# A change to a kernel

A Trainium2 kernel in Tile for eight cores. Each change is traced through the code before it is run; then its result is given, and at the end why.

## The inputs

From the reference program:

~~~python
D_MODEL = 1024
BATCH = 1
SEQ = 128
DEPTH = 2
DEC_BATCH = 1
DEC_SEQ = 512
PAST_LEN = 128
GRID_W = 64
POOL_WINDOWS = (2, 4, 8, 16)
POOL_GROUPS = 4
POOL_CH = D_MODEL // 16
POOL_WIDTH = POOL_GROUPS * POOL_CH
FNET_HEADS = 4
FNET_CH = D_MODEL // 16
FNET_WIDTH = FNET_HEADS * FNET_CH
ATTN_HEADS = 4
QK_DIM = D_MODEL // 16
V_DIM = 2 * QK_DIM
Q_WIDTH = ATTN_HEADS * 2 * QK_DIM
ATTN_WIDTH = ATTN_HEADS * V_DIM
IN_WIDTH = POOL_WIDTH + FNET_WIDTH + 2 * Q_WIDTH + ATTN_WIDTH
MIX_WIDTH = POOL_WIDTH + FNET_WIDTH + ATTN_WIDTH
IN_SPLITS = (POOL_WIDTH, POOL_WIDTH + FNET_WIDTH, POOL_WIDTH + FNET_WIDTH + Q_WIDTH, POOL_WIDTH + FNET_WIDTH + 2 * Q_WIDTH)
D_FF = 2816
N_MOD = 9
ROPE_BASE = 10000.0
ROPE_AXIS_DIM = QK_DIM // 2
Q_BLOCK = 128
ATTN_SCALE = QK_DIM ** -0.5
EPS = 1e-6
kernel_name = 'hybrid_pool_fourier_diffattn_prefix_step'
_drawn_inputs = setup_float32
def setup_float32(seed: int = 0) -> dict:
    key = jax.random.key(0)
    ks = jax.random.split(key, 25)
    def nrm(i, shape, s):
        return jax.random.normal(ks[i], shape, jnp.float32) * s
    return {
        'x_prompt': nrm(0, (BATCH, SEQ, D_MODEL), 1.0),
        'x_sample': nrm(1, (DEC_BATCH, DEC_SEQ, D_MODEL), 1.0),
        'cache_k': nrm(2, (DEC_BATCH, DEPTH, PAST_LEN, ATTN_HEADS, 2 * QK_DIM), 1.0),
        'cache_v': nrm(3, (DEC_BATCH, DEPTH, PAST_LEN, ATTN_HEADS, V_DIM), 1.0),
        'c': nrm(4, (DEC_BATCH, D_MODEL), 1.0),
        'c_ctx': nrm(5, (D_MODEL,), 1.0),
        'norm_g': 1.0 + nrm(6, (DEPTH, 3, D_MODEL), 0.1),
        'ada_w': nrm(7, (DEPTH, D_MODEL, N_MOD * D_MODEL), 0.5 * D_MODEL ** -0.5),
        'ada_b': nrm(8, (DEPTH, N_MOD * D_MODEL), 0.02),
        'ffn1_wi': nrm(9, (DEPTH, D_MODEL, 2 * D_FF), D_MODEL ** -0.5),
        'ffn1_wo': nrm(10, (DEPTH, D_FF, D_MODEL), D_FF ** -0.5),
        'ffn2_wi': nrm(11, (DEPTH, D_MODEL, 2 * D_FF), D_MODEL ** -0.5),
        'ffn2_wo': nrm(12, (DEPTH, D_FF, D_MODEL), D_FF ** -0.5),
        'w_in': nrm(13, (DEPTH, D_MODEL, IN_WIDTH), D_MODEL ** -0.5),
        'w_out': nrm(14, (DEPTH, MIX_WIDTH, D_MODEL), MIX_WIDTH ** -0.5),
        'q_norm_g': 1.0 + nrm(15, (DEPTH, QK_DIM), 0.1),
        'k_norm_g': 1.0 + nrm(16, (DEPTH, QK_DIM), 0.1),
        'lam_q1': nrm(17, (DEPTH, QK_DIM), 0.1),
        'lam_k1': nrm(18, (DEPTH, QK_DIM), 0.1),
        'lam_q2': nrm(19, (DEPTH, QK_DIM), 0.1),
        'lam_k2': nrm(20, (DEPTH, QK_DIM), 0.1),
        'attn_out_g': 1.0 + nrm(21, (DEPTH, V_DIM), 0.1),
        'pool_w': nrm(22, (DEPTH, POOL_GROUPS, POOL_CH, POOL_CH), POOL_CH ** -0.5),
        'pool_scale': 1.0 + nrm(23, (DEPTH, POOL_WIDTH), 0.1),
        'fnet_w': nrm(24, (DEPTH, FNET_HEADS, FNET_CH, FNET_CH), FNET_CH ** -0.5),
    }
def setup_float32(seed=0):
    import zlib
    import numpy as np
    out = dict(_drawn_inputs(seed))
    spreads = {}
    factors = {'q_norm_g': 5.733,
     'lam_q1': 8.0,
     'lam_k1': 7.757,
     'lam_q2': 2.868,
     'lam_k2': 8.0,
     'attn_out_g': 2.683,
     'pool_scale': 2.994}
    for name, (base, spread) in spreads.items():
        noise = np.random.default_rng([zlib.crc32(name.encode()), seed]).standard_normal(out[name].shape)
        drawn = base * np.exp(spread * noise) if base else spread * noise
        out[name] = jnp.asarray(drawn.astype(out[name].dtype))
    for name, factor in factors.items():
        out[name] = (out[name] * factor).astype(out[name].dtype)
    return out
def setup_inputs():
    return {k: jnp.asarray(v).astype(jnp.bfloat16) for k, v in setup_float32(0).items()}
~~~

## The kernel

This version passes the check below. Parts that the changes do not touch are left out, as marked.

~~~python
import math
import numpy as np
import ml_dtypes
import concourse.bass as bass
from concourse import mybir
from concourse.kernels.custom_comms.mesh import tile_mesh_allgather_device, tile_mesh_alltoall_device
BF = mybir.dt.bfloat16
F32 = mybir.dt.float32
ALU = mybir.AluOpType
ACTF = mybir.ActivationFunctionType
AX = mybir.AxisListType
GROUPS = [list(range(8))]
ALL = ("core_a", "core_b", "hbm")
D = 1024
FF = 2816
FC = FF // 8
EPS = 1e-6
SCALE = 64 ** -0.5
LAM_INIT = [0.8 - 0.6 * math.exp(-0.3 * l) for l in range(2)]
P_, S0, S1 = 0, 1, 2
STREAMS = [(512, 128, 1, 0), (0, 256, 2, 1), (256, 256, 2, 1)]
FT = [(0, 128), (128, 128), (256, 96)]
ADA = [(0, 16), (16, 48), (48, 72)]
# ... lines 24 to 37 left out
def _bf(a):
    return np.ascontiguousarray(np.asarray(a, dtype=np.float32).astype(ml_dtypes.bfloat16))
def _tables():
# ... lines 41 to 46 left out
    cos = np.tile(np.cos(ang), (2, 1))
    sin = np.tile(np.sin(ang), (2, 1))
# ... lines 49 to 54 left out
    def pool(L, w):
        i = np.arange(L)
        lo, hi = np.clip(i - w // 2, 0, L), np.clip(i + w // 2, 0, L)
        m = np.zeros((L, L))
        for a in range(L):
            m[a, lo[a]:hi[a]] = 1.0 / (hi[a] - lo[a])
        return m - np.eye(L)
    def dft(L):
        a = 2 * np.pi * (np.outer(np.arange(L), np.arange(L)) % L) / L
        return np.cos(a) / math.sqrt(L), np.sin(a) / math.sqrt(L)
# ... lines 65 to 69 left out
        for L in (512, 128):
# ... lines 71 to 95 left out
def kernel(tc, ins, outs):
    nc = tc.nc
    V, S, P, T, SY = nc.vector, nc.scalar, nc.gpsimd, nc.tensor, nc.sync
    con = {k: nc.inline_tensor(v, name="tab_" + k) for k, v in _tables().items()}
    pid = nc.partition_id()
    ET = mybir.EngineType
    from contextlib import ExitStack
    with ExitStack() as es:
# ... lines 104 to 106 left out
        py = es.enter_context(tc.psum_pool(name="py", bufs=2))
        pm = es.enter_context(tc.psum_pool(name="pm", bufs=2))
        es.enter_context(tc.manual_schedule(engines={ET.PE, ET.Activation, ET.DVE, ET.SP, ET.Pool}))
        def wt(shape, name, dt=BF):
            return wp.tile(shape, dt, name=name)
        def at(shape, name, dt=BF, bufs=None):
            return ap.tile(shape, dt, name=name) if bufs is None else ap.tile(shape, dt, name=name, bufs=bufs)
        def zt():
            return pz.tile([128, 2, 512], F32, name="zt")
        def yt(shape=(128, 512), dt=F32):
            return py.tile(list(shape), dt, name="yt")
        def mt(shape=(128, 512), dt=F32):
            return pm.tile(list(shape), dt, name="mt")
        def bcast(dst, src, pattern, stream):
            tile_mesh_allgather_device(tc, dst, src, pattern, replica_groups=GROUPS, stream=stream)
        last = [None]
        def mm(*a, **k):
            last[0] = T.matmul(*a, **k)
        def spin(k, ps=None):
            ps = mt() if ps is None else ps
            for _ in range(k):
                T.matmul(ps[:], junk[:, 0:128], junk[:], start=True, stop=True)
        def small_load(out, in_):
            S.dma_start(out=out, in_=in_)
        def load(out, in_, gate=None):
            d = SY.dma_start(out=out, in_=in_)
            g = last[0] if gate is None else gate
            if g is not None and gate is not False:
                tc.add_manual_dep(d.ins, g.ins.name,
                                  mybir.DependencyInfo(mybir.DependencyClass.Sync, mybir.DependencyReason.DATA),
                                  reason="load order")
# ... lines 138 to 146 left out
        def load_ada(l, g, gate=None):
            a, b = ADA[g]
            adas[l][g] = wp.tile([128, (b - a) * 128], BF, name=f"ada{g}")
            load(adas[l][g][:], ins["ada_w"][l, :, a * 128:b * 128], gate)
# ... lines 151 to 161 left out
        wi, wo = {}, {}
        def load_wi(l, which, j, gate=None):
            if j == 0:
                wi[l, which] = wt([128, 8, 2, FC], f"wi{which}")
            src = ins[f"ffn{which}_wi"]
            load(wi[l, which][:, :, j, :], src[l, :, bass.ds(pid * FC + j * FF, FC)].rearrange("(k p) f -> p k f", p=128),
                 gate)
        def load_wo(l, which, gate=None):
            o = wt([128, 3, D], f"wo{which}")
            so = ins[f"ffn{which}_wo"]
            load(o[:, 0:2, :], so[l, 0:256, :].rearrange("(k p) f -> p k f", p=128), gate)
            load(o[0:96, 2, :], so[l, 256:352, :], gate)
            wo[l, which] = o
# ... lines 175 to 185 left out
        adrc = {}
        def ada_mm(l, g):
            a, b = ADA[g]
            n = (b - a) * 2
            ps = mt((128, n))
            for i in range(b - a):
                mm(ps[:, 2 * i:2 * i + 2], adas[l][g][:, i * 128:(i + 1) * 128], cond[:], start=True, stop=True)
            part = at([128, n], f"adpart{g}", F32, bufs=1)
            r = V.tensor_copy(part[:], ps[:])
            rc = at([128, 8, n], f"adrecv{g}", F32, bufs=1)
            bcast(rc[:], part[:], "R p f -> S p R f", "ada")
            adrc[l, g] = rc
            return r
        def ada_post(l, g):
            a, b = ADA[g]
            rc = adrc[l, g]
            mv = mods[l][:, a:b, :]
            r = V.tensor_reduce(mv.rearrange("p g c -> p (g c)"), rc[:].rearrange("p r f -> p f r"), axis=AX.X, op=ALU.add)
            V.tensor_tensor(mv, mv, adab[l][:, a:b].unsqueeze(2).to_broadcast([128, b - a, 2]), op=ALU.add)
            m0, m1 = a // 8, b // 8
            V.tensor_copy(ownm[l][:, m0:m1, :].unsqueeze(2),
                          mv.rearrange("p (m k) c -> p m k c", k=8)[:, :, bass.ds(pid, 1), :])
            for s in range(3):
                if m0 <= 3 * s + 1 < m1:
                    V.scalar_tensor_tensor(gmod[l][:, s, :], ownm[l][:, 3 * s + 1, :], 1.0,
                                           vec[:, 3 * l + s:3 * l + s + 1].to_broadcast([128, 2]), op0=ALU.add, op1=ALU.mult)
                if s != 1 and m0 <= 3 * s + 2 < m1:
                    V.tensor_scalar(ownm[l][:, 3 * s + 2, :], ownm[l][:, 3 * s + 2, :], 0.5, None, op0=ALU.mult)
            return r
        xT = wt([128, 640], "xT", F32)
        HO = [2, 0, 0]
        hT = [wt([128, 8, HO[i] + n + 2 * t], f"hT{i}") for i, (_, n, t, _c) in enumerate(STREAMS)]
        yrecv = [wt([128, 8, n], f"yrecv{i}") for i, (_, n, t, _c) in enumerate(STREAMS)]
        msgs, sqs = [None] * 3, [None] * 3
        def norm_sq(ci):
            c0, n, t, c = STREAMS[ci]
            msgs[ci] = at([128, n + 2 * t], f"msg{ci}", bufs=1)
            sqs[ci] = at([128, n], f"sq{ci}", bufs=1)
            S.activation(sqs[ci][:], xT[:, c0:c0 + n], ACTF.Square)
        def norm_msg(l, s, ci):
            c0, n, t, c = STREAMS[ci]
            return V.tensor_scalar(msgs[ci][:, 0:n], xT[:, c0:c0 + n], gmod[l][:, s, c:c + 1], None, op0=ALU.mult)
        def norm_ss(ci):
            c0, n, t, c = STREAMS[ci]
            ps = mt((128, t))
            for i in range(t):
                mm(ps[:, i:i + 1], sqs[ci][:, i * 128:(i + 1) * 128], ones[:], start=True, stop=True)
            hl = msgs[ci][:, n:n + 2 * t].rearrange("p (t j) -> p t j", j=2)
            V.tensor_copy(hl[:, :, 0], ps[:])
            V.tensor_tensor(hl[:, :, 1], ps[:], hl[:, :, 0], op=ALU.subtract)
        def norm_send(l, s, ci):
            if ci == P_:
                V.tensor_copy(hT[P_][:, :, 0:2], mods[l][:, 24 * s:24 * s + 8, :])
            bcast(hT[ci][:, :, HO[ci]:], msgs[ci][:], "R p f -> S p R f", f"h{ci}")
        def norm_a(l, s, ci):
            norm_sq(ci)
            norm_msg(l, s, ci)
        def norm_b(l, s, ci):
            norm_ss(ci)
            norm_send(l, s, ci)
        def newton(out, x, shape):
            I32 = mybir.dt.int32
            sh, a = at(shape, "nw_s", I32), at(shape, "nw_a", F32)
            V.tensor_scalar(sh[:], x[:].bitcast(I32), 1, None, op0=ALU.logical_shift_right)
            V.tensor_scalar(out[:].bitcast(I32), sh[:], -1, 0x5F3759DF, op0=ALU.mult, op1=ALU.add)
            for _ in range(2):
                V.scalar_tensor_tensor(a[:], out[:], -0.5, out[:], op0=ALU.mult, op1=ALU.mult)
                V.tensor_tensor(a[:], a[:], x[:], op=ALU.mult)
                V.scalar_tensor_tensor(out[:], a[:], 1.5, out[:], op0=ALU.add, op1=ALU.mult)
        def rstd_a(ci, dve=False, mix=False):
            _, n, t, _c = STREAMS[ci]
            ss = at([128, t], f"ss{ci}", F32)
            V.tensor_reduce(ss[:], hT[ci][:, :, HO[ci] + n:].rearrange("p r (t j) -> p t r j", j=2), axis=AX.XY,
                                op=ALU.add)
            V.tensor_scalar(ss[:], ss[:], 1.0 / D, EPS, op0=ALU.mult, op1=ALU.add)
            rb = at([128, t], f"rb{ci}")
            rs = at([128, t], f"rs{ci}", F32)
            if dve:
                newton(rs, ss, [128, t])
                V.tensor_copy(rb[:], rs[:])
            else:
                P.tensor_tensor(rb[:], ss[:], neghalf[:, 0:t], op=ALU.pow)
                if mix:
                    P.tensor_tensor(rs[:], ss[:], neghalf[:, 0:t], op=ALU.pow)
            return rs, rb
        def rstd_b(ci, rb, width):
            _, n, t, _c = STREAMS[ci]
            ps = mt((128, n))
            for i in range(t):
                mm(ps[:, i * 128:(i + 1) * 128], rb[:, i:i + 1].to_broadcast([128, 128]), ident[:], start=True, stop=True)
            rT = at([128, width], f"rT{ci}", bufs=1)
            S.activation(rT[:, 0:n], ps[:], ACTF.Copy)
            return rT
        cbs = {}
        def ffn(l, s, ci, first=False):
# ... lines 281 to 283 left out
            h = hT[ci]
            pr = ci == P_
            off = HO[ci]
            if pr:
                cbs[l, s] = wt([128, 3, 2, 2], f"cb{which}", F32)
            cb = cbs[l, s]
            _, rb = rstd_a(ci, first)
            rT = None
            gs, pend = [], []
            def wi_mm(z, j, f):
                f0, fm = FT[f]
                for k in range(8):
                    mm(z[0:fm, j, 0:off + n], w[:, k, j, f0:f0 + fm], h[:, k, 0:off + n], start=k == 0, stop=k == 7)
            def consume(f, z):
                f0, fm = FT[f]
                if pr:
                    V.tensor_copy(cb[0:fm, f, :, :], z[0:fm, :, 0:2])
                tt = at([128, 2, n], f"tt{ci}", bufs=3 if pr else 2)
                V.tensor_tensor(tt[0:fm], z[0:fm, :, off:off + n], rT[0:fm, 0:n].unsqueeze(1).to_broadcast([fm, 2, n]),
                                op=ALU.mult)
                g = at([128, n], f"g{ci}_{f}", bufs=1)
                sl = at([128, n], f"sl{ci}", bufs=3 if pr else 2)
                S.activation(sl[0:fm], tt[0:fm, 0, :], ACTF.Silu, bias=cb[0:fm, f, 0, c:c + 1])
                def gate():
                    V.scalar_tensor_tensor(g[0:fm], tt[0:fm, 1, :], cb[0:fm, f, 1, c:c + 1], sl[0:fm], op0=ALU.add,
                                           op1=ALU.mult)
                gs.append(g)
                pend.append(gate)
            if pr:
                for f in range(3):
                    z = yt()[:, 0:260].rearrange("p (j f) -> p j f", j=2)
                    for j in range(2):
                        wi_mm(z, j, f)
                    if f == 1:
                        rT = rstd_b(ci, rb, n)
                        consume(0, prev)
                        consume(1, z)
# ... lines 321 to 327 left out
            else:
                for f in range(3):
                    z = zt()
                    wi_mm(z, 0, f)
                    yield
                    wi_mm(z, 1, f)
                    if f == 0:
                        rT = rstd_b(ci, rb, n)
                    else:
                        pend[f - 1]()
# ... lines 338 to 342 left out
            snd = ap.tile([128, 8, n], BF, name=f"snd{ci}", tag=f"snd{ci}", bufs=1)
            nd = 512 // n
            banks = [yt()[:], yt()[:]]
            if not pr:
                zy = zt()
                banks += [zy[:, 0, :], zy[:, 1, :]]
            def yb(b, f):
                f0, fm = FT[f]
                for i in range(nd):
                    d = b * nd + i
                    mm(banks[b][:, i * n:(i + 1) * n], wo[l, which][0:fm, f, d * 128:(d + 1) * 128], gs[f][0:fm, :],
                       start=f == 0 and i == 0, stop=f == 2 and i == nd - 1)
            for b in range(len(banks)):
                yb(b, 0)
            if pr:
                yield
            for b in range(len(banks)):
                yb(b, 1)
            yield
            sv = [snd[:, b * nd:(b + 1) * nd, :].rearrange("p d f -> p (d f)") for b in range(len(banks))]
            if not pr:
                yb(2, 2)
                yb(3, 2)
                S.activation(snd[:, 4:8, :].rearrange("p d f -> p (d f)"), zy[:].rearrange("p a b -> p (a b)"), ACTF.Copy)
            yb(0, 2)
            S.activation(sv[0], banks[0], ACTF.Copy)
            yb(1, 2)
            V.tensor_copy(sv[1], banks[1])
# ... lines 371 to 373 left out
        def residual(l, s, ci, y):
            c0, n, t, c = STREAMS[ci]
            dst = fin[ci][:] if l == 1 and s == 2 else xT[:, c0:c0 + n]
            V.scalar_tensor_tensor(dst, y, ownm[l][:, 3 * s + 2, c:c + 1], xT[:, c0:c0 + n], op0=ALU.mult, op1=ALU.add)
        def recv(l, s, ci):
            c0, n, t, c = STREAMS[ci]
            r = yrecv[ci]
            i = V.tensor_tensor(r[:, 0:4, :], r[:, 0:4, :], r[:, 4:8, :], op=ALU.add)
            V.tensor_tensor(r[:, 0:2, :], r[:, 0:2, :], r[:, 2:4, :], op=ALU.add)
            u1 = at([128, n], f"u1_{ci}", F32, bufs=1)
            V.tensor_tensor(u1[:], r[:, 0, :], r[:, 1, :], op=ALU.add)
            residual(l, s, ci, u1[:])
            return i
        def final(ci):
            c0, n, t, c = STREAMS[ci]
            tm = at([128, t, 128], f"tm{ci}", bufs=1)
            ps = mt((128, t, 128), BF)
            for i in range(t):
                T.transpose(ps[:, i, :], fin[ci][:, i * 128:(i + 1) * 128], ident[:])
            V.tensor_copy(tm[:], ps[:])
            full = ap.tile([128, t, 8, 128], BF, name=f"full{ci}", tag=f"snd{ci}", bufs=1)
            bcast(full[:], tm[:], "R p t f -> S p t R f", f"h{ci}")
            fv = full[:].rearrange("p t r f -> p t (r f)")
            if ci == P_:
                SY.dma_start(out=outs[0][0, :, :], in_=fv[:, 0, :])
            else:
                SY.dma_start(out=outs[1][0, c0:c0 + n, :].rearrange("(t p) f -> p t f", p=128), in_=fv)
        wqk, wvu, wuo, woo, kraw, vraw, polw, fnew, pscl = {}, {}, {}, {}, {}, {}, {}, {}, {}
        def load_win(l):
            a = wt([128, 8, 2, 128], "wqk_")
            b = wt([128, 8, 192], "wvu_")
            win = ins["w_in"]
            def cols(first, n, scale, sh=0):
                base = ((pid >> 1) & 3) * scale + first if sh else pid * scale + first
                return win[l, :, bass.ds(base, n)].rearrange("(k p) f -> p k f", p=128)
            load(a[:, :, 1, :], cols(1024, 128, 128, 1))
            load(a[:, :, 0, :], cols(512, 128, 128, 1))
            load(b[:, :, 0:128], cols(1536, 128, 128, 1))
            load(b[:, :, 128:192], cols(0, 64, 64))
            wqk[l], wvu[l] = a, b
        def load_small(l):
            kraw[l] = wt([128, 128], "kraw_")
            vraw[l] = wt([128, 128], "vraw_")
            small_load(kraw[l][:], ins["cache_k"][0, l, :, 0, :])
            small_load(vraw[l][:], ins["cache_v"][0, l, :, 0, :])
            polw[l] = wt([64, 64], "polw_")
            fnew[l] = wt([64, 64], "fnew_")
            pscl[l] = wt([64, 1], "pscl_")
            small_load(polw[l][:], ins["pool_w"][l, bass.ds(pid & 3, 1), :, :].rearrange("o c d -> (o c) d"))
            small_load(fnew[l][:], ins["fnet_w"][l, bass.ds(pid & 3, 1), :, :].rearrange("o c d -> (o c) d"))
            small_load(pscl[l][:], ins["pool_scale"][l, bass.ds((pid & 3) * 64, 64)].rearrange("(p o) -> p o", o=1))
        def load_wout(l):
            u = wt([64, 8, 128], "wuo_")
            o = wt([128, 4, 128], "woo_")
            load(u[:], ins["w_out"][l, 0:512, :].rearrange("(k p) f -> p k f", p=64))
            load(o[:], ins["w_out"][l, 512:1024, :].rearrange("(k p) f -> p k f", p=128))
            wuo[l], woo[l] = u, o
# ... lines 431 to 436 left out
        def own(name):
            c = con[name]
            if len(c.shape) == 3:
                return c[bass.ds(pid, 1), :, :].rearrange("o p f -> (o p) f")
            return c[bass.ds(pid, 1), :, :, :].rearrange("o p t f -> (o p) t f")
        def load_tabs():
            small_load(rotT[:], con["rotT"][:, :])
            small_load(blk[:], con["blk"][:, :])
            small_load(ac[:], own("ac"))
            small_load(mask[:], own("mask"))
            small_load(sel[:], own("sel"))
            small_load(small[:], own("small"))
        def load_lam():
            for j, nm in enumerate(("lam_q1", "lam_k1", "lam_q2", "lam_k2")):
                small_load(lamv[:, j, :, :], ins[nm][:, :].partition_broadcast(128))
        lp = wt([128, 2, 2, 64], "lp", F32)
        lame = wt([128, 2, 2], "lame", F32)
        neglam = wt([128, 2], "neglam", F32)
        def prep_lam_a():
            for j in range(2):
                V.tensor_tensor(lp[:, j, :, :], lamv[:, 2 * j, :, :], lamv[:, 2 * j + 1, :, :], op=ALU.mult)
            V.tensor_reduce(lame[:], lp[:], axis=AX.X, op=ALU.add)
        def prep_lam_b():
            S.activation(lame[:], lame[:], ACTF.Exp)
            for l in range(2):
                V.scalar_tensor_tensor(neglam[:, l:l + 1], lame[:, 1, l:l + 1], -LAM_INIT[l], lame[:, 0, l:l + 1],
                                       op0=ALU.add, op1=ALU.subtract)
        coskq = wt([128, 2, 384], "coskq")
        sinkq = wt([128, 2, 384], "sinkq")
        half = pid & 1
        def prep_sin():
            for ci in range(2):
                S.activation(sinkq[:, ci, 0:256], sinT[:, ci * 256:ci * 256 + 256], ACTF.Copy)
                S.activation(sinkq[:, ci, 256:384], sinT[:, bass.ds(half * 128 + ci * 256, 128)], ACTF.Copy)
        mixc = {}
        def prep_mix(l):
            kT = wt([128, 640], "kT_")
            vv = wt([128, 5, 192], "vv_")
# ... lines 475 to 481 left out
            V.scalar_tensor_tensor(wsel[:], fnew[l][:], mask[:, 1:2], wsel[:], op0=ALU.mult, op1=ALU.add)
            sc = wt([64, 1], "sc_", F32)
            V.scalar_tensor_tensor(sc[:], pscl[l][:], mask[:, 0:1], mask[:, 1:2], op0=ALU.mult, op1=ALU.add)
            sbf = wt([128, 8, 2], "sbf_")
            V.tensor_copy(sbf[:], mods[l][:, 24:32, :])
            rk, rq = wt([128, 128], "rk_"), wt([128, 128], "rq_")
            S.activation(rk[:], rotT[:], ACTF.Copy, scale=kg)
            S.activation(rq[:], rotT[:], ACTF.Copy, scale=qg[:])
            S.activation(vv[:, 0, 0:128], vraw[l][:], ACTF.Copy)
            mixc[l] = dict(kT=kT, vv=vv, qg=qg, kg=kg, rk=rk, rq=rq, og=og, sc=sc, wsel=wsel, sbf=sbf)
        def prep_mix_pe(l):
            mc = mixc[l]
            tp = mt((128, 128), BF)
            T.transpose(tp[:], kraw[l][:], ident[:])
            S.activation(mc["kT"][:, 0:128], tp[:], ACTF.Copy)
            ps = mt((128, 64))
            mm(ps[:], ac[:], mc["wsel"][:], start=True, stop=True)
            mc["ast"] = wt([128, 64], "ast_")
            S.activation(mc["ast"][:], ps[:], ACTF.Copy)
        def prep_cos(l):
            mc = mixc[l]
            for ci in range(2):
                S.activation(coskq[:, ci, 0:256], cosT[:, ci * 256:ci * 256 + 256], ACTF.Copy, scale=mc["kg"])
                S.activation(coskq[:, ci, 256:384], cosT[:, bass.ds(half * 128 + ci * 256, 128)], ACTF.Copy,
                             scale=mc["qg"][:])
        def prep_cvu(l):
            cvu = wt([128, 2, 192], "cvu_", F32)
            ps = mt((128, 2, 192))
            for c in range(2):
                for k in range(8):
                    mm(ps[:, c, :], mixc[l]["sbf"][:, k, c:c + 1].to_broadcast([128, 128]), wvu[l][:, k, :], start=k == 0,
                       stop=k == 7)
            S.activation(cvu[:], ps[:], ACTF.Copy)
            mixc[l]["cvu"] = cvu
        qTs = {}
        def mix_in(l, ci):
            c0, n, t, c = STREAMS[ci]
            mc = mixc[l]
            h = hT[ci]
            pr = ci == P_
            off = HO[ci]
            rs, rb = rstd_a(ci, mix=True)
            if pr:
                mc["cb"] = wt([128, 2, 2], "cbm_", F32)
                mc["kP"] = wt([128, 128], "kP_")
                mc["vP"] = wt([128, 192], "vP_")
                mc["q"] = wt([128, 320], "q_")
            cb = mc["cb"]
            nq = 128
            if not pr:
                hq = ap.tile([128, 8, 128], BF, name="hq", tag=f"snd{ci}", bufs=1)
                V.tensor_copy(hq[:], h[:, :, bass.ds(half * 128, 128)])
            yield
            z = yt()
            zk = z[:, 0:off + n]
            zq = z[:, off + n:2 * off + n + nq]
            for k in range(8):
                mm(zk, wqk[l][:, k, 1, :], h[:, k, 0:off + n], start=k == 0, stop=k == 7)
            for k in range(8):
                mm(zq, wqk[l][:, k, 0, :], h[:, k, 0:off + n] if pr else hq[:, k, :], start=k == 0, stop=k == 7)
            w = n + nq
            rT = rstd_b(ci, rb, w)
            V.tensor_copy(rT[:, n:w], rT[:, 0:n] if pr else rT[:, bass.ds(half * 128, 128)])
            if pr:
                zv = z[:, 0:260].rearrange("p (j f) -> p j f", j=2)
                V.tensor_copy(cb[:], zv[:, :, 0:2])
            tq = at([128, w], "hn_t", F32)
            if pr:
                V.tensor_tensor(tq[:].rearrange("p (j f) -> p j f", j=2), zv[:, :, 2:130],
                                rT[:].rearrange("p (j f) -> p j f", j=2), op=ALU.mult)
            else:
                V.tensor_tensor(tq[:], z[:, 0:w], rT[:], op=ALU.mult)
            sq = at([128, w], "hn_sq")
            S.activation(sq[:, 0:n], tq[:, 0:n], ACTF.Square, bias=cb[:, 0, c:c + 1])
            S.activation(sq[:, n:w], tq[:, n:w], ACTF.Square, bias=cb[:, 1, c:c + 1])
            yield
            z2 = yt((128, t, 192))
# ... lines 559 to 563 left out
            for i in range(nt):
                mm(ps[:, i, :], sq[:, i * 128:(i + 1) * 128], blk[:], start=True, stop=True)
            ms = at([128, nt, 2], "hn_ms", F32)
            V.tensor_scalar(ms[:], ps[:], 1.0 / 64, EPS, op0=ALU.mult, op1=ALU.add)
            rr = at([128, nt, 2], "hn_rr")
            P.tensor_tensor(rr[:], ms[:], neghalf[:, 0:2 * nt].rearrange("p (a b) -> p a b", b=2), op=ALU.pow)
            for i in range(t):
                dst = mc["vP"][:] if pr else mc["vv"][:, 1 + (ci - 1) * 2 + i, :]
                V.scalar_tensor_tensor(dst, z2[:, i, :], rs[:, i:i + 1], mc["cvu"][:, c, :], op0=ALU.mult, op1=ALU.add)
            yield
            px = mt((128, w))
            for i in range(nt):
                for a in range(2):
                    mm(px[a * 64:a * 64 + 64, i * 128:(i + 1) * 128], rr[:, i, a:a + 1].to_broadcast([128, 64]), ident[:],
                       start=True, stop=True)
            qn = at([128, w], "hn_qn")
            V.scalar_tensor_tensor(qn[:, 0:n], tq[:, 0:n], cb[:, 0, c:c + 1], px[:, 0:n], op0=ALU.add, op1=ALU.mult)
            V.scalar_tensor_tensor(qn[:, n:w], tq[:, n:w], cb[:, 1, c:c + 1], px[:, n:w], op0=ALU.add, op1=ALU.mult)
            if pr:
                V.tensor_scalar(mc["kP"][:], qn[:, 0:n], mc["kg"], None, op0=ALU.mult)
                V.tensor_scalar(mc["q"][:, 256:320], qn[:, bass.ds(half * 64 + 128, 64)], mc["qg"][:], None, op0=ALU.mult)
# ... lines 585 to 587 left out
            rp = mt((128, w))
            mm(rp[:, 0:n], mc["rk"][:], qn[:, 0:n], start=True, stop=True)
            mm(rp[:, n:w], mc["rq"][:], qn[:, n:w], start=True, stop=True)
            m1 = at([128, w], "hn_m1", bufs=1)
            V.tensor_tensor(m1[:], qn[:], coskq[:, ci - 1, :], op=ALU.mult)
            m2 = at([128, w], "hn_m2", bufs=1)
            V.tensor_tensor(m2[:], rp[:], sinkq[:, ci - 1, :], op=ALU.mult)
            k0 = 128 + (ci - 1) * 256
            V.tensor_tensor(mc["kT"][:, k0:k0 + 256], m1[:, 0:n], m2[:, 0:n], op=ALU.add)
            q0 = (ci - 1) * 128
            V.tensor_tensor(mc["q"][:, q0:q0 + 128], m1[:, n:w], m2[:, n:w], op=ALU.add)
            yield
        urecv = wt([64, 8, 640], "urecv")
        orecv = wt([128, 8, 320], "orecv")
        def umix(l, pr):
            mc = mixc[l]
            n = 128 if pr else 512
            ps = yt()
            for j in range(2):
                if pr:
                    mm(ps[j * 64:j * 64 + 64, 0:128], mc["vP"][:, 128:192], small[:, j * 128:(j + 1) * 128], start=True,
                       stop=True)
                else:
                    for i in range(4):
                        mm(ps[j * 64:j * 64 + 64, :], mc["vv"][:, 1 + i, 128:192], big[:, i, j * 512:(j + 1) * 512],
                           start=i == 0, stop=i == 3)
            st = at([128, n], f"ust{n}", bufs=1)
            S.activation(st[:], ps[:, 0:n], ACTF.Copy)
            yield
            ps = yt()
            mm(ps[0:64, 0:n], mc["ast"][:], st[:], start=True, stop=True)
            um = at([64, n], f"um{n}", bufs=1)
            S.activation(um[:], ps[0:64, 0:n], ACTF.Copy, scale=mc["sc"][:])
            bcast(urecv[:, :, 512:640] if pr else urecv[:, :, 0:512], um[:], "R p f -> S p R f", "mu")
            yield
        def attend(l, q0, m, pr):
            mc = mixc[l]
            kT, q = mc["kP"] if pr else mc["kT"], mc["q"]
            nk = 128 if pr else 640
            nt = nk // 128
            tag = "p" if pr else "s"
            prs, sums = [], at([128, 2], f"sums{tag}", F32)
            for c in range(2):
                if pr:
                    zp = zt() if c == 0 else zp
                    sc = zp[:, c, :]
                else:
                    sc = zt()[:].rearrange("p a b -> p (a b)")
                for a in range(0, nk, 512):
                    b = min(a + 512, nk)
                    mm(sc[0:m, a:b], q[c * 64:c * 64 + 64, q0:q0 + m], kT[c * 64:c * 64 + 64, a:b], start=True, stop=True)
                mx = at([128, 1], f"mx{tag}{c}", F32)
                V.tensor_reduce(mx[0:m], sc[0:m, 0:nk], axis=AX.X, op=ALU.max, negate=True)
                pb = at([128, nk], f"pr{tag}{c}")
                S.activation(pb[0:m], sc[0:m, 0:nk], ACTF.Exp, bias=mx[0:m], accum_out=sums[0:m, c:c + 1])
                prs.append(pb)
                yield
            k = at([128, 1], f"kf{tag}", F32)
            V.reciprocal(k[0:m], sums[0:m, 1:2])
            V.scalar_tensor_tensor(k[0:m], k[0:m], neglam[0:m, l:l + 1], sums[0:m, 0:1], op0=ALU.mult, op1=ALU.mult)
            dg = at([128, 2, 128], f"dg{tag}")
            kd = at([128, 128], f"kd{tag}", F32, bufs=1)
            V.tensor_scalar(kd[0:m, 0:m], ident[0:m, 0:m], k[0:m], None, op0=ALU.mult)
            V.tensor_copy(dg[0:m, 0, 0:m], kd[0:m, 0:m])
            V.tensor_tensor(dg[0:m, 1, 0:m], kd[0:m, 0:m], dg[0:m, 0, 0:m], op=ALU.subtract)
            s2 = at([128, 1], f"s2{tag}", F32)
            V.scalar_tensor_tensor(s2[0:m], sums[0:m, 0:1], EPS, sums[0:m, 0:1], op0=ALU.mult, op1=ALU.mult)
            yield
            wps = zt()[:].rearrange("p a b -> p (a b)")
            for i in range(nt):
                for j in range(3):
                    mm(wps[:, i * m:(i + 1) * m], prs[min(j, 1)][0:m, i * 128:(i + 1) * 128],
                       ident[0:m, 0:m] if j == 0 else dg[0:m, j - 1, 0:m], start=j == 0, stop=j == 2)
            wT = at([128, nt * m], f"wT{tag}")
            if q0 == 0:
                V.tensor_copy(wT[:], wps[:, 0:nt * m])
            else:
                S.activation(wT[:], wps[:, 0:nt * m], ACTF.Copy)
            yield
            po = yt()
            for i in range(nt):
                v = mc["vP"][:, 0:128] if pr else mc["vv"][:, i, 0:128]
                mm(po[0:m, 0:128], wT[:, i * m:(i + 1) * m], v, start=i == 0, stop=i == nt - 1)
            osq = at([128, 128], f"osq{tag}")
            ss = at([128, 1], f"oss{tag}", F32)
            S.activation(osq[0:m], po[0:m, 0:128], ACTF.Square, accum_out=ss[0:m])
            yield
            V.scalar_tensor_tensor(ss[0:m], ss[0:m], 1.0 / 128, s2[0:m], op0=ALU.mult, op1=ALU.add)
# ... lines 676 to 685 left out
            yield
        def newcache(l):
            mc = mixc[l]
            tp = mt((128, 128), BF)
            T.transpose(tp[:], mc["kP"][:], ident[:])
            kv = at([128, 128], "kv", bufs=1)
            V.tensor_scalar(kv[:], tp[:], sel[:, 0:1], None, op0=ALU.mult)
            V.scalar_tensor_tensor(kv[:], mc["vP"][:, 0:128], sel[:, 1:2], kv[:], op0=ALU.mult, op1=ALU.add)
            kr = wt([128, 8, 128], f"kvrecv{l}")
            bcast(kr[:], kv[:], "R p f -> S p R f", "kv")
            return kr
        def store_cache(l, kr):
            v = kr[:].rearrange("p (h s) f -> p h s f", s=2)
            SY.dma_start(out=outs[2][0, l, :, :, :], in_=v[:, :, 0, :])
            SY.dma_start(out=outs[3][0, l, :, :, :], in_=v[:, :, 1, :])
        def mix_out(l, ci):
            c0, n, t, c = STREAMS[ci]
            y = yt()
            for r in range(8):
                mm(y[:, 0:n], wuo[l][:, r, :], urecv[:, r, c0:c0 + n], start=r == 0, stop=False)
            yield
            q0 = {P_: 256, S0: 0, S1: 128}[ci]
            for h in range(4):
                mm(y[:, 0:n].rearrange("p (s j) -> p s j", s=2), woo[l][:, h, :], orecv[:, 2 * h:2 * h + 2, q0:q0 + n // 2],
                   start=False, stop=h == 3)
            residual(l, 1, ci, y[:, 0:n])
            yield
        def drive(gen, hooks):
            for i, _ in enumerate(gen):
                for f in hooks.get(i, ()):
                    f()
        def nx(g):
            return lambda: next(g, None)
        def L(f, *a):
            return lambda: f(*a)
        def run(g):
            for _ in g:
                pass
        def xpose(t):
            tp = mt((128, 128), BF)
            T.transpose(tp[:], xs_raw[:, t, :] if t < 4 else xp_raw[:], ident[:])
            V.tensor_copy(xT[:, t * 128:(t + 1) * 128], tp[:])
        xpose(4)
        tp = mt((128, 6), BF)
        T.transpose(tp[:], vec_raw[0:6, :], ident[0:6, 0:6])
        V.tensor_copy(vec[:, 0:6], tp[:])
        tp = mt((128, 72), BF)
        T.transpose(tp[:], adab_raw[0][:], ident[0:72, 0:72])
        V.tensor_copy(adab[0][:], tp[:])
        norm_sq(P_)
        g0 = ada_mm(0, 0)
        load_wi(0, 1, 0, g0)
        norm_ss(P_)
        for t in range(4):
            xpose(t)
        norm_sq(S0)
        norm_sq(S1)
        ada_post(0, 0)
        g1 = norm_msg(0, 0, P_)
        norm_send(0, 0, P_)
        load_wi(0, 1, 1, g1)
        norm_msg(0, 0, S0)
        norm_ss(S0)
        norm_send(0, 0, S0)
        norm_msg(0, 0, S1)
        norm_ss(S1)
        norm_send(0, 0, S1)
        def load_vecs():
            for j, nm in enumerate(("q_norm_g", "k_norm_g")):
                for hlf in range(2):
                    small_load(vec_raw[6 + 2 * j:8 + 2 * j, hlf * 64:hlf * 64 + 64], ins[nm][:, :])
            small_load(vec_raw[10:12, :], ins["attn_out_g"][:, :])
            small_load(adab_raw[1][:], ins["ada_b"][1, :].rearrange("(g p) -> g p", p=128))
        def prep_vec():
            tp = mt((128, 12), BF)
            T.transpose(tp[:], vec_raw[:], ident[0:12, 0:12])
            V.tensor_copy(vec[:, 6:12], tp[:, 6:12])
            tp = mt((128, 72), BF)
            T.transpose(tp[:], adab_raw[1][:], ident[0:72, 0:72])
            V.tensor_copy(adab[1][:], tp[:])
        def load_rope():
            load(cosT[:], con["cos"][:, :])
            load(sinT[:], con["sin"][:, :])
        def load_big():
            load(big[:], own("big"))
        def table(func):
            S.activation(warm[:], warm[:], func)
        spin(4)
        f0 = ffn(0, 0, P_, True)
        next(f0)
        load_wo(0, 1)
        next(f0)
        load_ada(0, 1)
        next(f0)
        load_vecs()
        load_tabs()
        run(f0)
        drive(ffn(0, 0, S0), {
            0: [L(ada_mm, 0, 1), L(load_win, 0), L(load_small, 0)],
            2: [L(ada_post, 0, 1)],
            3: [L(recv, 0, 0, P_), L(norm_a, 0, 1, P_), load_rope],
            5: [L(norm_b, 0, 1, P_), prep_vec, L(load_ada, 0, 2)],
            6: [L(prep_mix, 0)],
            7: [],
        })
        for l in range(2):
            mp = mix_in(l, P_)
            up = umix(l, True)
            m0 = mix_in(l, S0)
            apn = attend(l, 256, 64, True)
            hooks = {
                0: [nx(mp)],
                1: [L(recv, l, 0, S0), L(norm_a, l, 1, S0)],
                2: [nx(mp)],
                3: [],
                4: [L(norm_b, l, 1, S0), nx(mp)],
                5: [nx(mp), nx(up)],
                6: [nx(m0)],
                7: [nx(up)],
            }
            if l == 0:
                hooks[0] += [L(prep_mix_pe, 0), load_big]
                hooks[1] += [L(prep_cvu, 0), load_lam]
                hooks[2] += [L(load_wi, 0, 2, 0), prep_sin]
                hooks[3] += [L(ada_mm, 0, 2)]
                hooks[4] += [L(load_wi, 0, 2, 1)]
                hooks[5] += [L(ada_post, 0, 2)]
                hooks[6] += [prep_lam_a, L(load_wout, 0), L(load_ada, 1, 0)]
            drive(ffn(l, 0, S1), hooks)
            if l == 0:
                prep_lam_b()
            else:
                table(ACTF.Exp)
            next(apn)
            next(apn)
            next(m0)
            if l == 0:
                prep_cos(0)
            next(apn)
            next(m0)
            r = recv(l, 0, S1)
            if l == 0:
                load_wo(0, 2, r)
            norm_a(l, 1, S1)
            next(apn)
            next(m0)
            norm_b(l, 1, S1)
            next(apn)
            next(m0)
            next(apn)
            kr = newcache(l)
            if l == 0:
                load_wi(1, 1, 0)
            next(apn)
            if l == 0:
                ada_mm(1, 0)
            table(ACTF.Silu)
            m1 = mix_in(l, S1)
            next(m1)
            next(m1)
            mo = mix_out(l, P_)
            next(mo)
            next(mo)
            norm_a(l, 2, P_)
            next(m1)
            us = umix(l, False)
            next(us)
            norm_b(l, 2, P_)
            next(m1)
            next(us)
            if l == 0:
                ada_post(1, 0)
                load_wi(1, 1, 1)
            next(m1)
            fp = ffn(l, 2, P_)
            next(fp)
            next(fp)
            a0, a1 = attend(l, 0, 128, False), attend(l, 128, 128, False)
            next(a0)
            next(a0)
            next(fp)
            table(ACTF.Exp)
            next(a1)
            next(a0)
            next(fp)
            next(a1)
            next(fp)
            next(a0)
            run(fp)
            if l == 0:
                load_wo(1, 1)
            next(a0)
            next(a1)
            next(a0)
            next(a1)
            next(a0)
            next(a1)
            next(a1)
            x0, x1 = mix_out(l, S0), mix_out(l, S1)
            next(x0)
            next(a1)
            table(ACTF.Silu)
            next(x0)
            norm_a(l, 2, S0)
            next(x1)
            norm_b(l, 2, S0)
            recv(l, 2, P_)
            if l == 0:
                norm_a(1, 0, P_)
            next(x1)
            norm_a(l, 2, S1)
            spin(2)
            norm_b(l, 2, S1)
            if l == 0:
                norm_b(1, 0, P_)
            else:
                final(P_)
            store_cache(l, kr)
            spin(4)
            if l == 0:
                drive(ffn(0, 2, S0), {
                    0: [L(load_ada, 1, 1)],
                    2: [L(load_win, 1), L(load_small, 1)],
                    4: [L(load_ada, 1, 2)],
                    5: [L(ada_mm, 1, 1)],
                    6: [L(load_wout, 1)],
                })
                drive(ffn(1, 0, P_), {0: [L(ada_post, 1, 1)]})
                drive(ffn(0, 2, S1), {
                    1: [L(recv, 0, 2, S0), L(norm_a, 1, 0, S0)],
                    3: [L(recv, 1, 0, P_), L(norm_a, 1, 1, P_)],
                    4: [L(norm_b, 1, 0, S0)],
                    5: [L(norm_b, 1, 1, P_)],
                    6: [L(ada_mm, 1, 2)],
                })
                load_wi(1, 2, 0)
                drive(ffn(1, 0, S0), {
                    0: [L(ada_post, 1, 2)],
                    1: [L(recv, 0, 2, S1), L(norm_a, 1, 0, S1), L(load_wi, 1, 2, 1)],
                    3: [L(load_wo, 1, 2), L(prep_mix, 1)],
                    4: [L(norm_b, 1, 0, S1)],
                    5: [L(prep_mix_pe, 1)],
                    6: [L(prep_cos, 1)],
                    7: [L(prep_cvu, 1)],
                })
            else:
                drive(ffn(1, 2, S0), {})
                drive(ffn(1, 2, S1), {
                    1: [L(recv, 1, 2, S0)],
                    3: [L(final, S0)],
                })
                recv(1, 2, S1)
                final(S1)
~~~

## The check

Each version is built for the chip and then run in the instruction-level simulator with its race detector on. The run must end, and the outputs must be finite and agree with the reference within bounds. A version can fail by a data race, a semaphore race, a deadlock, NaN or inf, wrong values, a read of memory that it has not written, or a refusal by the build. The simulator fills memory that was never written with NaN and refuses most reads of bytes that still belong to an earlier tile. Tile gives a tile its slot at its first write; tiles of one tag take their slots in the order in which the code first writes them, while other ready work may be reordered; a deadlock over slots is found when the kernel is built.

## Change 1, to the kernel above

~~~diff
--- before.py
+++ after.py
@@ -520,7 +520,7 @@
             h = hT[ci]
             pr = ci == P_
             off = HO[ci]
-            rs, rb = rstd_a(ci, mix=True)
+            rs, rb = rstd_a(ci, dve=ci == S1, mix=True)
             if pr:
                 mc["cb"] = wt([128, 2, 2], "cbm_", F32)
                 mc["kP"] = wt([128, 128], "kP_")
@@ -628,11 +628,7 @@
             tag = "p" if pr else "s"
             prs, sums = [], at([128, 2], f"sums{tag}", F32)
             for c in range(2):
-                if pr:
-                    zp = zt() if c == 0 else zp
-                    sc = zp[:, c, :]
-                else:
-                    sc = zt()[:].rearrange("p a b -> p (a b)")
+                sc = zt()[:].rearrange("p a b -> p (a b)")
                 for a in range(0, nk, 512):
                     b = min(a + 512, nk)
                     mm(sc[0:m, a:b], q[c * 64:c * 64 + 64, q0:q0 + m], kT[c * 64:c * 64 + 64, a:b], start=True, stop=True)
@@ -760,6 +756,7 @@
             tp = mt((128, 12), BF)
             T.transpose(tp[:], vec_raw[:], ident[0:12, 0:12])
             V.tensor_copy(vec[:, 6:12], tp[:, 6:12])
+        def prep_vec2():
             tp = mt((128, 72), BF)
             T.transpose(tp[:], adab_raw[1][:], ident[0:72, 0:72])
             V.tensor_copy(adab[1][:], tp[:])
@@ -770,7 +767,7 @@
             load(big[:], own("big"))
         def table(func):
             S.activation(warm[:], warm[:], func)
-        spin(4)
+        spin(3)
         f0 = ffn(0, 0, P_, True)
         next(f0)
         load_wo(0, 1)
@@ -781,12 +778,12 @@
         load_tabs()
         run(f0)
         drive(ffn(0, 0, S0), {
-            0: [L(ada_mm, 0, 1), L(load_win, 0), L(load_small, 0)],
-            2: [L(ada_post, 0, 1)],
-            3: [L(recv, 0, 0, P_), L(norm_a, 0, 1, P_), load_rope],
-            5: [L(norm_b, 0, 1, P_), prep_vec, L(load_ada, 0, 2)],
-            6: [L(prep_mix, 0)],
-            7: [],
+            0: [L(load_win, 0), L(load_small, 0)],
+            1: [L(ada_mm, 0, 1)],
+            3: [L(ada_post, 0, 1), load_rope],
+            5: [L(recv, 0, 0, P_), L(norm_a, 0, 1, P_), L(load_ada, 0, 2)],
+            6: [L(norm_b, 0, 1, P_), load_big, L(prep_mix, 0)],
+            7: [prep_vec],
         })
         for l in range(2):
             mp = mix_in(l, P_)
@@ -794,142 +791,134 @@
             m0 = mix_in(l, S0)
             apn = attend(l, 256, 64, True)
             hooks = {
-                0: [nx(mp)],
+                0: [],
                 1: [L(recv, l, 0, S0), L(norm_a, l, 1, S0)],
-                2: [nx(mp)],
-                3: [],
+                2: [],
+                3: [nx(mp)],
                 4: [L(norm_b, l, 1, S0), nx(mp)],
-                5: [nx(mp), nx(up)],
+                5: [nx(mp)],
                 6: [nx(m0)],
-                7: [nx(up)],
+                7: [nx(mp)],
             }
             if l == 0:
-                hooks[0] += [L(prep_mix_pe, 0), load_big]
-                hooks[1] += [L(prep_cvu, 0), load_lam]
-                hooks[2] += [L(load_wi, 0, 2, 0), prep_sin]
-                hooks[3] += [L(ada_mm, 0, 2)]
-                hooks[4] += [L(load_wi, 0, 2, 1)]
-                hooks[5] += [L(ada_post, 0, 2)]
-                hooks[6] += [prep_lam_a, L(load_wout, 0), L(load_ada, 1, 0)]
+                hooks[0] += [prep_vec2, L(load_wi, 0, 2, 0)]
+                hooks[1] += [load_lam]
+                hooks[2] += [L(load_wi, 0, 2, 1), L(prep_mix_pe, 0), prep_sin]
+                hooks[3] += [L(ada_mm, 0, 2), L(prep_cvu, 0)]
+                hooks[4] += [L(load_wout, 0)]
+                hooks[5] += [L(load_wo, 0, 2)]
+                hooks[6] += [L(ada_post, 0, 2), prep_lam_a]
             drive(ffn(l, 0, S1), hooks)
             if l == 0:
                 prep_lam_b()
             else:
                 table(ACTF.Exp)
+            next(up)
             next(apn)
             next(apn)
             next(m0)
+            next(up)
+            next(m0)
+            recv(l, 0, S1)
+            norm_a(l, 1, S1)
+            next(apn)
+            spin(3)
+            norm_b(l, 1, S1)
+            next(m0)
+            next(apn)
             if l == 0:
                 prep_cos(0)
-            next(apn)
-            next(m0)
-            r = recv(l, 0, S1)
-            if l == 0:
-                load_wo(0, 2, r)
-            norm_a(l, 1, S1)
-            next(apn)
-            next(m0)
-            norm_b(l, 1, S1)
-            next(apn)
             next(m0)
             next(apn)
-            kr = newcache(l)
-            if l == 0:
-                load_wi(1, 1, 0)
             next(apn)
-            if l == 0:
-                ada_mm(1, 0)
-            table(ACTF.Silu)
             m1 = mix_in(l, S1)
             next(m1)
+            next(apn)
+            table(ACTF.Silu)
             next(m1)
             mo = mix_out(l, P_)
             next(mo)
+            next(m1)
             next(mo)
             norm_a(l, 2, P_)
-            next(m1)
             us = umix(l, False)
             next(us)
             norm_b(l, 2, P_)
             next(m1)
             next(us)
-            if l == 0:
-                ada_post(1, 0)
-                load_wi(1, 1, 1)
             next(m1)
             fp = ffn(l, 2, P_)
             next(fp)
             next(fp)
             a0, a1 = attend(l, 0, 128, False), attend(l, 128, 128, False)
             next(a0)
-            next(a0)
             next(fp)
             table(ACTF.Exp)
+            next(a0)
             next(a1)
             next(a0)
             next(fp)
             next(a1)
-            next(fp)
             next(a0)
             run(fp)
-            if l == 0:
-                load_wo(1, 1)
             next(a0)
             next(a1)
             next(a0)
             next(a1)
             next(a0)
+            x0, x1 = mix_out(l, S0), mix_out(l, S1)
+            next(x0)
             next(a1)
             next(a1)
-            x0, x1 = mix_out(l, S0), mix_out(l, S1)
-            next(x0)
             next(a1)
             table(ACTF.Silu)
             next(x0)
             norm_a(l, 2, S0)
-            next(x1)
+            spin(2)
             norm_b(l, 2, S0)
             recv(l, 2, P_)
             if l == 0:
-                norm_a(1, 0, P_)
+                norm_sq(P_)
+            next(x1)
             next(x1)
             norm_a(l, 2, S1)
             spin(2)
             norm_b(l, 2, S1)
-            if l == 0:
-                norm_b(1, 0, P_)
-            else:
+            kr = newcache(l)
+            if l == 1:
                 final(P_)
-            store_cache(l, kr)
             spin(4)
             if l == 0:
                 drive(ffn(0, 2, S0), {
-                    0: [L(load_ada, 1, 1)],
-                    2: [L(load_win, 1), L(load_small, 1)],
-                    4: [L(load_ada, 1, 2)],
-                    5: [L(ada_mm, 1, 1)],
-                    6: [L(load_wout, 1)],
+                    0: [L(load_ada, 1, 0)],
+                    1: [L(load_wi, 1, 1, 0)],
+                    2: [L(load_wi, 1, 1, 1)],
+                    3: [L(load_wo, 1, 1)],
+                    5: [L(ada_mm, 1, 0), L(load_ada, 1, 1), L(store_cache, 0, kr)],
+                    7: [L(load_win, 1), L(load_small, 1)],
                 })
-                drive(ffn(1, 0, P_), {0: [L(ada_post, 1, 1)]})
                 drive(ffn(0, 2, S1), {
+                    0: [L(ada_post, 1, 0), L(norm_msg, 1, 0, P_)],
                     1: [L(recv, 0, 2, S0), L(norm_a, 1, 0, S0)],
-                    3: [L(recv, 1, 0, P_), L(norm_a, 1, 1, P_)],
+                    3: [L(norm_b, 1, 0, P_), L(load_ada, 1, 2)],
                     4: [L(norm_b, 1, 0, S0)],
-                    5: [L(norm_b, 1, 1, P_)],
-                    6: [L(ada_mm, 1, 2)],
+                    5: [L(ada_mm, 1, 1), L(load_wout, 1)],
+                    7: [],
                 })
+                drive(ffn(1, 0, P_), {})
                 load_wi(1, 2, 0)
                 drive(ffn(1, 0, S0), {
-                    0: [L(ada_post, 1, 2)],
+                    0: [L(ada_post, 1, 1)],
                     1: [L(recv, 0, 2, S1), L(norm_a, 1, 0, S1), L(load_wi, 1, 2, 1)],
-                    3: [L(load_wo, 1, 2), L(prep_mix, 1)],
+                    2: [L(ada_mm, 1, 2)],
+                    3: [L(recv, 1, 0, P_), L(norm_a, 1, 1, P_), L(load_wo, 1, 2)],
                     4: [L(norm_b, 1, 0, S1)],
-                    5: [L(prep_mix_pe, 1)],
-                    6: [L(prep_cos, 1)],
-                    7: [L(prep_cvu, 1)],
+                    5: [L(norm_b, 1, 1, P_), L(prep_mix, 1)],
+                    6: [L(ada_post, 1, 2)],
+                    7: [L(prep_mix_pe, 1), L(prep_cos, 1), L(prep_cvu, 1)],
                 })
             else:
-                drive(ffn(1, 2, S0), {})
+                drive(ffn(1, 2, S0), {5: [L(store_cache, 1, kr)]})
                 drive(ffn(1, 2, S1), {
                     1: [L(recv, 1, 2, S0)],
                     3: [L(final, S0)],
~~~

### Trace

1. The diff, hunk by hunk.
 - `rstd_a(ci, dve=ci == S1, mix=True)`: rstd of S1 moves from `P.tensor_tensor(... pow)` to `newton`, touching `nw_s`, `nw_a`, `rs`, `rb`.
 - `attend`: the prompt stream takes one `zt()` per `c` instead of halves of one tile.
 - `prep_vec` is split: `vec[:, 6:12]` stays in it, `adab[1]` goes to `prep_vec2`.
 - `spin(4)` becomes `spin(3)`, touching an `mt` bank.
 - `ffn(0,0,S0)` hooks: `ada_mm`, `ada_post`, `recv`, `norm_a`, `norm_b`, `load_big` and `prep_vec` move.
 - The loop over `l`: the steps of `mp`, `up`, `apn`, `m0`, `m1`, `a0`, `a1`, `x0`, `x1` are reordered. `load_wo(0,2)`, `newcache`, `store_cache` and the layer 1 loads move later or earlier.
 - Layer 1 `ffn` drives: the `ada`, norm and load hooks are redistributed.

2. `rstd_a` with `dve=True`. `newton(rs, ss, [128, t])` writes `rs`, then `V.tensor_copy(rb[:], rs[:])`. `mix_in` reads both `rs` (scalar at `z2`) and `rb` (in `rstd_b`). Does skipping the `mix` branch leave `rs` unwritten? No: `newton` writes `out[:].bitcast(I32)` before reading `out`. All operands are [128, 2] in SBUF on VectorE.

3. `attend` with `zt()` per `c`. For the prompt nk = 128, so `for a in range(0, 128, 512)` has one trip writing columns 0..127 of the tile's first bank. `V.tensor_reduce` and `S.activation` read `sc[0:m, 0:128]`, the same columns. The old second half sat in another bank; now it sits in another tile. Each tile is consumed in its own step, so its slot frees without a later step being needed.

4. Generator counts, since a bare `next` raises if a generator ends.
 - `apn` had 7 calls; the new order has two, one after `norm_a(l,1,S1)`, one after the fourth `m0`, two after `prep_cos`/`m0`, one after `next(m1)`: 7.
 - `m0` had 5: hook 6, then four bare calls. The new order also has hook 6 plus four.
 - `m1` has 5 before and after. `a0` and `a1` have 7 each. `us`, `up` and `mo` have 2, `x0` and `x1` 2.
 - `mp` has four `nx` calls in both, now at hooks 3, 4, 5, 7.
 No count changes.

5. Is `coskq` written before S0's rope? Three visible yields of `mix_in` precede `rp`, and five steps are consumed, so the one further yield lies in left-out lines between `qn` and `rp`. The fifth `next(m0)` follows `prep_cos(0)`. `m1` follows too. `cvu` is read in the third step of `mp` (hook 5), and `prep_cvu` is at hook 3. Closed.

6. S1's `vv` rows must precede `umix(l, False)`, which reads `mc["vv"][:, 1 + i, 128:192]` for i = 0..3. The third `next(m1)` comes between the two `next(mo)` calls, before `next(us)`. `big` is loaded by `load_big` in the first drive. Closed.

7. The first drive, run by hand. `ffn(0,0,S0)` has hooks 0 to 7.
 - Hook 1: `ada_mm(0,1)`. Hook 3: `ada_post(0,1)` writes `mods[0][:, 16:48]` and `ownm` entries 2..5.
 - Hook 5: `recv(0,0,P_)` reads `ownm` entry 2; `norm_a(0,1,P_)` reads `gmod[0][:,1,:]`. Both come after hook 3.
 - Hook 6: `L(norm_b, 0, 1, P_), load_big, L(prep_mix, 0)`.
 - Hook 7: `prep_vec`.
 The old order ran `prep_vec` at hook 5 and `prep_mix` at hook 6. Which of `prep_mix`'s reads come from `prep_vec`?

8. `prep_vec` is the printed writer `V.tensor_copy(vec[:, 6:12], tp[:, 6:12])`. The six columns are the transposed rows 6..11 of `vec_raw`, which `load_vecs` fills with `q_norm_g`, `k_norm_g` and `attn_out_g`. The only earlier printed write of `vec` is `V.tensor_copy(vec[:, 0:6], tp[:])`, so columns 6..11 are unwritten at hook 6.

9. `prep_mix(0)` uses the gains at once: `S.activation(rk[:], rotT[:], ACTF.Copy, scale=kg)` and `S.activation(rq[:], rotT[:], ACTF.Copy, scale=qg[:])`, and stores `og`. Their definitions are in lines 475 to 481, left out. No other printed code loads those gains on chip; the gain rows of `load_vecs` have no other consumer than `prep_vec`. `kg` is used as an access pattern without `[:]`, unlike `qg[:]`, which fits a column of `vec`.

10. Could dependency tracking repair the order? Bass is traced in code order. A read of `vec[:, 6:12]` traced before its write becomes a write-after-read edge, so the write waits for the read. The manual schedule also covers PE, Activation, DVE, SP and Pool. Nothing moves `prep_vec` ahead.

11. What does the read meet? `vec` has a live slot since columns 0..5 were written, so the tile is not another tile's. Its columns 6..11 hold the simulator's NaN fill. ScalarE computes, per the Trainium skill's ScalarE page, `func(scale * in + bias)`: NaN times any `rotT` entry is NaN, zeros included. Hence `rk` and `rq` are NaN, and `coskq` is affected only if its gain tile was copied early. `rp` then carries NaN into `m2`, `kT`, `q` and the attention.

12. Layer 1 does not repeat it: `prep_mix(1)` runs long after `prep_vec`. `prep_vec2` runs in hook 0 of `ffn(0,0,S1)`, before the only readers of `adab[1]`, the `ada_post(1, g)` calls.

13. The remaining layer 1 moves. `norm_sq(P_)` allocates and `norm_msg(1,0,P_)` follows `ada_post(1,0)` in the S1 drive; `norm_b(1,0,P_)` is at hook 3, before `ffn(1,0,P_)`. `recv(1,0,P_)` at hook 3 reads `ownm[1]` entry 2 from `ada_post(1,1)` at hook 0. `prep_mix(1)` at hook 5 reads `mods[1][:, 24:32]` from the same call. `load_wo(1,1)` and both `load_wi(1,1,·)` precede `ffn(1,0,P_)`.

14. PSUM slots near `x0`. `next(x0)` opens a `yt` that stays live across a1's fifth to seventh steps; `po` takes the second of `bufs=2`. Whether lines 676 to 685 ask for a third is not printed, so it stays unjudged.

15. Weighing. The order of `prep_mix(0)` before `prep_vec` is certain on every schedule, and it is met in the first drive. The unseen definitions of `qg` and `kg` are the only gap, and the printed loads leave no other source. The forecast is failure by NaN: the never-written gain columns enter ScalarE's scale and spread to attention. A report naming the unwritten read itself is the near alternative.

Verdict before the run: it produces NaN or inf (chance of passing: 7 in 100).

### Result

The version read memory that it had not written, or went out of bounds.

~~~text
concourse.bass_interp.WorkerFailure: Worker process crashed during simulation: 1 (exit code 1), 2 (exit code 1), 3 (exit code 1), 4 (exit code 1), 5 (exit code 1), 6 (exit code 1), 7 (exit code 1), 8 (exit code 1)
Worker 1 raised RuntimeError: Attempt to read data for sbuf tensor vec_153 (id: 27) accessed memory that's uninitialized
(The other workers' errors are in this exception's `raised`, and on stderr.)
~~~

## Trying a fix

Steps 8 to 11 found this fault: `vec_153` is tile `vec`, whose columns 6 to 11 `prep_mix(0)` likely reads at hook 6 before `prep_vec` writes them at hook 7. Ids 1 to 8 are workers; 27 is the tensor's id. Running `prep_mix(0)` after `prep_vec` supplies the gains.

~~~diff
--- before.py
+++ after.py
@@ -783,6 +783,6 @@
             3: [L(ada_post, 0, 1), load_rope],
             5: [L(recv, 0, 0, P_), L(norm_a, 0, 1, P_), L(load_ada, 0, 2)],
-            6: [L(norm_b, 0, 1, P_), load_big, L(prep_mix, 0)],
-            7: [prep_vec],
+            6: [L(norm_b, 0, 1, P_), load_big],
+            7: [prep_vec, L(prep_mix, 0)],
         })
         for l in range(2):
~~~

Hook 7 now writes `vec[:, 6:12]` before `prep_mix(0)` reads it, and the first consumers of `mixc[0]` come in the next drive. No tile or generator step is added. What remains is a fault hidden behind the first, in the reordered layer 1 loads. Passing is more likely than not. Chance of passing: 82 in 100.

The patched version passed the check.

The pass confirms that `prep_mix(0)` read columns that `prep_vec` had yet to write, and it bears out the "likely", which rested on left-out lines. It does not test the other hunks one by one, and the patched version was not run on a chip. The patch cures the fault. It gives up `prep_mix(0)` at hook 6, one hook earlier; returning `prep_vec` to hook 5 would be another place to mend.

## Why change 1 failed

The rule is from the message: a read of unwritten SBUF bytes like this one stops the run. Tile cannot help, because a read traced before the write only makes the write wait for the read. The unchanged kernel was protected by `prep_vec` in hook 5, ahead of `L(prep_mix, 0)` in hook 6. A chip would be harmed too, by the code's order: the gains would be whatever bytes SBUF held (not run).

The trace in hindsight. The cause was right, but the failure named was not: the trace forecast NaN, while the run stopped at the read itself. Steps 7, 8 and 10 decided it. Step 11 is false: "Hence `rk` and `rq` are NaN"; the simulator refused the read of `vec`, so neither value was used. Step 15 is false for the same reason: "failure by NaN"; it named the unwritten read only as the alternative. The counts that step 4 lists hold, but its "No count changes" is false: `fp`, which it does not list, goes from five `next` calls to four, harmlessly, because `run(fp)` takes the remaining steps. Step 9 inferred the gains' source across left-out lines, and the message together with the pass bears that out. Step 5 also rests on a guess about where the unprinted yield stands. Step 14's open doubt about `yt` slots is settled by the build: a deadlock over slots is found when the kernel is built, and the failing version, with the same lines, reached the simulator.

To carry over. When a change moves preparation calls between hooks, list for each moved reader the call that writes its columns, and check that the writer still comes first in code order. A slice of a tile written earlier does not cover its other columns.
